# A change to a kernel

A Trainium2 kernel in raw Bass. Each change is traced through the code before it is run; then its result is given, and at the end why.

## The inputs

From the reference program:

~~~python
D_MODEL = 1024
BATCH = 1
SEQ = 256
DEPTH = 1
N_HEADS = 8
HEAD_DIM = 64
ATTN_WIDTH = N_HEADS * HEAD_DIM
CONV_WIDTH = D_MODEL // 2
CONV_KERNEL = 31
MOBA_BLOCK = 256
MOBA_TOPK = 3
Q_CHUNK = 64
D_FF = 4 * D_MODEL
EPS = 1e-6
IN_COLS = 3 * ATTN_WIDTH + 2 * CONV_WIDTH + 2 * D_MODEL
kernel_name = "hybrid_moba_conformer_conv_block"
_drawn_inputs = setup_inputs
def setup_inputs(seed: int = 0) -> dict:
    key = jax.random.key(seed)
    ks = jax.random.split(key, 20)
    n = jax.random.normal
    f = jnp.float32
    return {
        "x": n(ks[0], (BATCH, SEQ, D_MODEL), f),
        "g_mix": 1.0 + 0.02 * n(ks[1], (DEPTH, D_MODEL), f),
        "w_in": n(ks[2], (DEPTH, D_MODEL, IN_COLS), f) * D_MODEL ** -0.5,
        "b_glu": 0.02 * n(ks[3], (DEPTH, 2 * CONV_WIDTH), f),
        "w_dw": n(ks[4], (DEPTH, CONV_KERNEL, CONV_WIDTH), f) * CONV_KERNEL ** -0.5,
        "b_dw": 0.02 * n(ks[5], (DEPTH, CONV_WIDTH), f),
        "ln_g": 1.0 + 0.02 * n(ks[6], (DEPTH, CONV_WIDTH), f),
        "ln_b": 0.02 * n(ks[7], (DEPTH, CONV_WIDTH), f),
        "w_conv_pw": n(ks[8], (DEPTH, CONV_WIDTH, D_MODEL), f) * CONV_WIDTH ** -0.5,
        "b_conv_pw": 0.02 * n(ks[9], (DEPTH, D_MODEL), f),
        "w_attn_up": n(ks[10], (DEPTH, ATTN_WIDTH, D_MODEL), f) * ATTN_WIDTH ** -0.5,
        "w_out": n(ks[11], (DEPTH, D_MODEL, D_MODEL), f) * D_MODEL ** -0.5,
        "g_ffn": 1.0 + 0.02 * n(ks[12], (DEPTH, D_MODEL), f),
        "w_ff1": n(ks[13], (DEPTH, D_MODEL, D_FF), f) * D_MODEL ** -0.5,
        "w_ff2": n(ks[14], (DEPTH, D_FF, D_MODEL), f) * D_FF ** -0.5,
        "g_final": 1.0 + 0.02 * n(ks[15], (D_MODEL,), f),
    }
def setup_inputs(seed=0):
    import zlib
    import numpy as np
    out = dict(_drawn_inputs(seed))
    spreads = {}
    factors = {'g_mix': 6.01,
     'b_glu': 8.0,
     'b_dw': 12.966,
     'ln_g': 26.14,
     'ln_b': 26.5,
     'b_conv_pw': 18.977,
     'g_ffn': 8.832,
     'g_final': 8.102}
    for name, (base, spread) in spreads.items():
        noise = np.random.default_rng([zlib.crc32(name.encode()), seed]).standard_normal(out[name].shape)
        drawn = base * np.exp(spread * noise) if base else spread * noise
        out[name] = __import__('jax').numpy.asarray(drawn.astype(out[name].dtype))
    for name, factor in factors.items():
        out[name] = (out[name] * factor).astype(out[name].dtype)
    return out
~~~

## The kernel

This version passes the check below. Parts that the changes do not touch are left out, as marked.

~~~python
from contextlib import ExitStack
import concourse.bass as bass
from concourse import mybir
P = 128
T = 256
TT = T // P
D = 1024
KD = D // P
HEADS, HD = 8, 64
A = HEADS * HD
C = D // 2
CC = C // P
TAPS = 31
F = 4 * D
W = 512
HK = 4
# ... lines 17 to 19 left out
SLOTS = 4
# ... lines 21 to 25 left out
ORDER = [3, 4, 0, 1, 2, 5, 6, 7, 8]
UG, Q, K, V, GA, GC = 1, 2, 3, 4, 5, 7
U_ATTN = 2 * len(ORDER)
U_CONV = U_ATTN + 2
# ... lines 30 to 32 left out
U_LOOP = U_FF + 2
U_LAST = U_LOOP + 4 * (FB - 1)
UNITS = U_LAST + 2
assert U_LOOP % SLOTS == 0
# ... lines 37 to 54 stand in the diff
ALU = mybir.AluOpType
ACT = mybir.ActivationFunctionType
AX = mybir.AxisListType
V_BGLU, V_BDW, V_LNG, V_LNB, V_GFFN = 0, 8, 12, 16, 20
VROWS = 28
DW_ROWS = 112
def conv_share(step):
    first = sum(CONV_AT[m] for m in CONV_AT if m < step)
    return range(first, first + CONV_AT.get(step, 0))
def conv_before(m):
    tap, c = CONV[m]
    return CONV.index((tap - 1, c)) if tap > 1 else None
def build(nc, x, g_mix, w_in, b_glu, w_dw, b_dw, ln_g, ln_b, w_conv_pw, b_conv_pw,
# ... lines 68 to 75 left out
    wff2_v = w_ff2.rearrange("l (f c p) n -> (l f) p c n", p=P, c=HK)
    def unit_source(n):
        if n < U_ATTN:
            b, half = divmod(n, 2)
            rows = win_v[:, HK * half:HK * half + HK]
            return rows[:, :, ORDER[b] * W:ORDER[b] * W + W]
# ... lines 82 to 85 left out
        if n < U_FF:
            half, col = divmod(n - U_OUT, 2)
            return wout_v[:, HK * half:HK * half + HK, col * W:col * W + W]
        return wff1_v[:, HK * (n - U_FF):HK * (n - U_FF) + HK, 0:W]
    def glu_source(n, part):
        b, half = divmod(n, 2)
        col = (ORDER[0] + part) * W + b * W // 2
        return win_v[:, HK * half:HK * half + HK, col:col + W // 2]
    with ExitStack() as ctx:
        def sb(name, shape, dt=F32):
            return ctx.enter_context(nc.sbuf_tensor(name, shape, dt))
        def sem(name):
            return ctx.enter_context(nc.semaphore(name))
# ... lines 99 to 112 stand in the diff
        o_t = sb("o_t", [P, CC, T])
        PAD = TAPS - 1
        z = sb("z", [P, CC, PAD + T])
        conv = sb("conv", [P, CC, T])
        zn = sb("zn", [P, TT, C])
        gmix = sb("gmix", [P, KD])
        vec = sb("vec", [P, VROWS])
        dw = sb("dw", [P, TAPS * CC])
# ... lines 121 to 129 left out
        rstd = sb("rstd", [P, 3 + TT, TT])
# ... lines 131 to 137 left out
        psums = sb("psums", [P, PAIRS, 4])
        rinv = sb("rinv", [P, PAIRS, 4])
        root = sb("root", [P, 1])
        gmix_rows = o_t[0:KD, 2, 0:P]
# ... lines 142 to 147 stand in the diff
        ps = ctx.enter_context(nc.psum_tensor("ps", [P, 8, W], F32))
        TB, SB0 = 4, 6
        def x_chunk(k):
            bank = (4, 5, 2, 2, 3, 3, 7, 7)[k]
            return ps[:, bank, k % 2 * T:k % 2 * T + T]
        def tile_chunks(bank, t):
            return ps[:, bank + t, :].rearrange("p (c t) -> p c t", c=4)
        def o_pair():
            return ps[:, TB + 1, T:2 * T]
        def chunks(bank):
            return ps[:, bank:bank + 2, :].rearrange("p b n -> p (b n)").rearrange("p (c t) -> p c t", c=4)
        raw_full = [sem(f"raw_full{i}") for i in range(SLOTS)]
        x_full = [sem(f"x_full{t}") for t in range(TT)]
        first_parts = [sem(f"first_parts{part}") for part in range(2)]
# ... lines 162 to 183 left out
        used = sem("used")
# ... lines 185 to 188 left out
        vec_made = sem("vec_made")
# ... lines 190 to 194 left out
        rstd_made = sem("rstd_made")
        evac = sem("evac")
        gate_made = sem("gate_made")
        glu_tr = sem("glu_tr")
        glu_sig = sem("glu_sig")
# ... lines 200 to 205 stand in the diff
        zn_tr = sem("zn_tr")
        silu_sig = sem("silu_sig")
        silu_lin = sem("silu_lin")
# ... lines 209 to 217 stand in the diff
        masked = sem("masked")
        max_made = sem("max_made")
        nbias_made = sem("nbias_made")
        exp_made = sem("exp_made")
# ... lines 222 to 261 left out
        def _(sp):
            def load(n, source):
                if n >= SLOTS:
                    sp.wait_ge(lo_made, n - SLOTS + 1)
                sp.dma_start(raw[:, n % SLOTS], source).then_inc(raw_full[n % SLOTS], 16)
            def load_halves(n, rows, full):
                for part in range(2):
                    sp.dma_start(raw[:, n, rows, part * W // 2:(part + 1) * W // 2],
                                 glu_source(n, part)[:, rows]).then_inc(full, 16)
            for t in range(TT):
                sp.dma_start(res[:, t], x_v[:, t]).then_inc(x_full[t], 16)
            for part in range(2):
                sp.dma_start(raw[:, 0, 0, part * W // 2:(part + 1) * W // 2],
                             glu_source(0, part)[:, 0]).then_inc(first_parts[part], 16)
# ... lines 276 to 284 left out
            load_halves(3, slice(2, HK), raw_full[3])
            for n in range(4, U_LOOP):
                load(n, unit_source(n))
                if n == 8:
                    sp.dma_start(bias_bc[:], b_conv_pw.to_broadcast([P, D])).then_inc(bias_full, 16)
                if n == U_LOOP - 1:
                    sp.wait_ge(bias_set, 2 * TT)
                    sp.dma_start(gfin_bc[:], g_final.rearrange("(a d) -> a d", a=1).to_broadcast([P, D])).then_inc(bc_full, 16)
            with sp.Fori(0, FB - 1) as i:
                for j in range(4):
                    if j < 2:
                        source = wff1_v[:, HK * j:HK * j + HK, bass.ds(i * W + W, W)]
                    else:
                        source = wff2_v[bass.ds(i, 1), :, :, (j - 2) * W:(j - 1) * W].rearrange("f p c n -> p (f c) n")
                    sp.wait_ge(lo_made, i * 4 + (U_LOOP + j - SLOTS + 1))
# ... lines 300 to 307 left out
        def _(pool):
# ... lines 309 to 318 left out
            pool.wait_ge(ident_made, 1)
            pool.wait_ge(const_made, 3)
            def inverse_root(k, source, count):
                pool.wait_ge(ms_made, count)
# ... lines 323 to 328 stand in the diff
        def _(act):
            act.dma_start(gmix_rows, g_mix.rearrange("l (c p) -> (l c) p", p=P)).then_inc(gmix_full, 16)
            for row, v in ((V_BGLU, b_glu), (V_BDW, b_dw), (V_LNG, ln_g), (V_LNB, ln_b), (V_GFFN, g_ffn)):
                rows = v.shape[1] // P
                act.dma_start(o_t[row:row + rows, 0, 0:P], v.rearrange("l (c p) -> (l c) p", p=P)).then_inc(vec_full, 16)
            def high(n):
                act.wait_ge(raw_full[n % SLOTS], raw_count(n))
                if n >= SLOTS:
                    act.wait_ge(used, n - SLOTS + 1)
                part = slice(0, HK) if n > 3 else slice(2, HK)
                nc.scalar.copy(w_hi[:, n % SLOTS, part], raw[:, n % SLOTS, part]).then_inc(hi_made, 1)
            act.wait_ge(zero_made, 1)
            nc.scalar.activation(first_sig[:], zero_b[:, 0:1], ACT.Sigmoid)
            def square_input(t):
                nc.scalar.activation(nat[:, t], res[:, t], ACT.Square, accum_out=sq_sum[:, 0, t:t + 1]).then_inc(sq_made, 1)
            act.wait_ge(gmix_tr, 1)
            nc.scalar.copy(gmix[:], ps[:, SB0, 0:KD]).then_inc(gmix_made, 1)
            act.wait_ge(gmix_made, 1)
            for pair in range(4):
                for k in (2 * pair, 2 * pair + 1):
                    act.wait_ge(x_tr, 1 if k == 0 else pair + 2)
                    nc.scalar.activation(a_hi[:, k], x_chunk(k), ACT.Copy, scale=gmix[:, k:k + 1]).then_inc(xt_hi, 1)
                if pair == 0:
                    act.wait_ge(first_full, 32)
                    nc.scalar.copy(w_hi[:, 0, 1], raw[:, 0, 1]).then_inc(first_hi[1], 1)
                if pair == 1:
                    high(0)
                if pair == 2:
                    act.wait_ge(second_full, 32)
                    nc.scalar.copy(w_hi[:, 1, 0:2], raw[:, 1, 0:2]).then_inc(second_hi, 1)
            high(1)
            act.wait_ge(third_full, 32)
            nc.scalar.copy(w_hi[:, 2, 0:2], raw[:, 2, 0:2]).then_inc(third_hi, 1)
# ... lines 362 to 366 left out
            act.wait_ge(fourth_full, 32)
            nc.scalar.copy(w_hi[:, 3, 0:2], raw[:, 3, 0:2]).then_inc(fourth_hi, 1)
            def queries_out():
# ... lines 370 to 387 stand in the diff
                    g, col = divmod(b - GA, 2)
                    dst, fn = gates[:, g, :, col * W:col * W + W], ACT.Sigmoid
                for t in range(TT):
# ... lines 391 to 398 stand in the diff
                    nc.scalar.activation(probs[:, 256 * h:256 * h + 256], ps[:, SB0 + h, 0:256], ACT.Exp,
                                         bias=nbias[:, p, h:h + 1], scale=q_scale[:, 1:2], accum_out=psums[:, p, h:h + 1])
                for h in range(2):
                    last = nc.scalar.activation(probs[:, 512 + 128 * h:640 + 128 * h], ps[:, SB0 + h, 256:384],
                                                ACT.Exp, bias=nbias[:, p, 2 + h:3 + h], scale=q_scale[:, 0:1],
                                                accum_out=psums[:, p, 2 + h:3 + h])
                last.then_inc(exp_made, 1)
            def normalise(p):
                act.wait_ge(rinv_made, p + 1)
                act.wait_ge(exp_made, p + 1)
                for h in range(2):
                    part = probs[:, 256 * h:256 * h + 256]
                    nc.scalar.activation(part, part, ACT.Copy, scale=rinv[:, p, h:h + 1])
                for h in range(2):
                    part = probs[:, 512 + 128 * h:640 + 128 * h]
                    last = nc.scalar.activation(part, part, ACT.Copy, scale=rinv[:, p, 2 + h:3 + h])
                last.then_inc(norm_made, 1)
            def o_out(p):
                act.wait_ge(pv_done, p + 1)
                nc.scalar.copy(o_t[:, p], o_pair()).then_inc(ot_made, 1)
            def probs_out(p):
                act.wait_ge(p_tr, p + 1)
# ... lines 421 to 426 stand in the diff
                    act.wait_ge(m_attn, 2 * col + t + 1)
                    nc.scalar.copy(ps[:, 2 * (1 - col) + t], bias_bc[:, col * W:col * W + W]).then_inc(bias_set, 1)
            for n in range(U_LOOP):
                if n == U_ATTN + 1:
                    set_bias(0)
                if n == S_VEC:
                    take(0)
                    act.wait_ge(vec_tr, 1)
                    nc.scalar.copy(vec[:], ps[:, SB0, P:P + VROWS]).then_inc(vec_made, 1)
                    act.wait_ge(dw_tr, 1)
                    nc.scalar.copy(dw[:], ps[:, SB0 + 1, P:P + TAPS * CC]).then_inc(vec_made, 1)
# ... lines 438 to 440 left out
                if n in GLU_AT:
                    act.wait_ge(vec_made, 1)
                    for c in (2 * GLU_AT[n], 2 * GLU_AT[n] + 1):
                        act.wait_ge(glu_tr, c + 1)
                        nc.scalar.activation(conv[:, c], ps[:, TB + c, T:2 * T], ACT.Sigmoid,
                                             bias=vec[:, V_BGLU + CC + c:V_BGLU + CC + c + 1]).then_inc(glu_sig, 1)
                    high(n + AHEAD)
                    act.wait_ge(vec_made, 2)
                    act.wait_ge(const_made, 4)
                    for c in (2 * GLU_AT[n], 2 * GLU_AT[n] + 1):
                        act.wait_ge(z_made, c + 1)
                        nc.scalar.activation(conv[:, c], z[:, c, 0:T], ACT.Identity, scale=dw[:, c:c + 1],
# ... lines 453 to 461 stand in the diff
                if S_ATT + 2 <= n < S_ATT + 2 + PAIRS:
                    o_out(n - S_ATT - 2)
                if S_ATT + 1 <= n <= S_ATT + PAIRS:
# ... lines 465 to 467 left out
                    normalise(n - S_ATT)
                if n == S_ATT + PAIRS - 1:
                    take(GA)
# ... lines 471 to 477 stand in the diff
                    act.wait_ge(ot_made, PAIRS)
                    nc.scalar.copy(b_hi[:, 0:CC], o_t[:]).then_inc(o_hi, 1)
                if n == S_SILU:
                    for c in range(CC):
                        act.wait_ge(zn_tr, 1)
                        nc.scalar.activation(conv[:, c], chunks(SB0)[:, c], ACT.Sigmoid, bias=vec[:, V_LNB + c:V_LNB + c + 1],
                                             scale=vec[:, V_LNG + c:V_LNG + c + 1]).then_inc(silu_sig, 1)
                    for half in range(2):
                        act.wait_ge(silu_made, half + 1)
                        pair = slice(2 * half, 2 * half + 2)
                        nc.scalar.copy(b_hi[:, CC + 2 * half:CC + 2 * half + 2], silu_x[:, pair]).then_inc(cz_hi, 1)
                if n in (U_CONV + 1, U_OUT):
                    col, bank = n - U_CONV - 1, (TB, SB0)[n - U_CONV - 1]
                    for t in range(TT):
                        act.wait_ge(m_tr, 2 * col + t + 1)
                        nc.scalar.copy(a_hi[:, 4 * col:4 * col + 4, t * P:t * P + P], tile_chunks(bank, t)).then_inc(m_hi, 1)
                if n in (U_OUT + 3, U_FF):
                    half = 0 if n == U_OUT + 3 else 1
                    act.wait_ge(h_tr, half + 1)
                    for c in range(4):
                        k = 4 * half + c
                        nc.scalar.activation(b_hi[:, k], chunks(2 - 2 * half)[:, c], ACT.Copy,
                                             scale=vec[:, V_GFFN + k:V_GFFN + k + 1]).then_inc(h_hi, 1)
                if n == U_FF:
                    for t in range(TT):
                        nc.scalar.activation(nat[:, t], res[:, t], ACT.Square,
                                             accum_out=sq_sum[:, 1, t:t + 1]).then_inc(sq_made, 1)
            def cross_out(blocks, units):
                for half in range(2):
                    if half == 0:
                        act.wait_ge(ff1_half, blocks)
                    else:
                        act.wait_ge(used, units)
                    nc.scalar.copy(hid[:, 2 * half:2 * half + 2],
                                   ps[:, TB + 2 * half:TB + 2 * half + 2, T:2 * T]).then_inc(cross_made, 1)
            def hidden_high(dst, blocks):
                act.wait_ge(square_made, blocks)
                nc.scalar.copy(dst[:, 0:4], hid_sq).then_inc(f_hi, 1)
            act.wait_ge(sq_made, 2 * TT)
            act.wait_ge(ms_made, 3)
            act.wait_ge(h_lo, KD)
            for t in range(TT):
                for col in range(2):
                    nc.scalar.activation(ps[:, 2 * t + col], res[:, t, col * W:col * W + W], ACT.Copy,
                                         scale=ms[:, 1, t:t + 1]).then_inc(sums_set, 1)
            cross_out(1, U_LOOP)
            with act.Fori(0, FB - 1) as i:
                for j in range(4):
                    slot = (j + AHEAD_LOOP) % SLOTS
                    act.wait_ge(raw_full[slot], i * 16 + raw_count(U_LOOP + j + AHEAD_LOOP))
                    act.wait_ge(used, i * 4 + (U_LOOP + j + AHEAD_LOOP - SLOTS + 1))
                    nc.scalar.copy(w_hi[:, slot], raw[:, slot]).then_inc(hi_made, 1)
                    if j == 0:
                        act.wait_ge(used, i * 4 + U_LOOP)
# ... lines 532 to 536 left out
            act.wait_ge(used, U_LAST)
            act.wait_ge(sum_made, 2 * FB)
            nc.scalar.copy(ps[:, TB, 0:T], ps[:, 3, T:W]).then_inc(last_moved, 1)
# ... lines 540 to 544 left out
            def last_root():
                act.wait_ge(sq_made, 2 * TT + 5)
                act.wait_ge(mean_part, 3)
                nc.scalar.activation(root[:], sq_sum[:, 2, 4:5], ACT.Sqrt, bias=sq_sum[:, 1, 3:4],
                                     scale=1.0 / D).then_inc(root_made, 1)
            def scaled_out(t, at):
                act.wait_ge(rstd_made, 3 + t)
                act.wait_ge(y_scaled, 2 + 3 * t)
                nc.scalar.activation(res[:, t, at:D], gates[:, 0, t, at:D], ACT.Copy,
                                     scale=rstd[:, 3 + t, 0:1]).then_inc(out_made_act, 1)
# ... lines 555 to 566 left out
        def _(dve):
# ... lines 568 to 572 left out
            def low_pair(n, pair, made):
                part = slice(2 * pair, 2 * pair + 2)
                nc.vector.tensor_tensor(w_lo[:, n, part], raw[:, n, part], w_hi[:, n, part].bitcast(F32),
                                        ALU.subtract).then_inc(made, 1)
            for part in range(2):
                cols = slice(part * W // 2, (part + 1) * W // 2)
                dve.wait_ge(first_parts[part], 16)
                nc.vector.tensor_copy(w_hi[:, 0, 0, cols], raw[:, 0, 0, cols]).then_inc(first_hi[0], 1)
# ... lines 581 to 606 left out
            nc.vector.tensor_scalar(ms[:, 0], sq_sum[:, 0, 0:TT], 1.0 / D, EPS, ALU.mult, ALU.add).then_inc(ms_made, 1)
# ... lines 608 to 611 left out
            def conv_products(step):
                for m in conv_share(step):
                    tap, c = CONV[m]
                    if tap == 1:
                        dve.wait_ge(conv_first, c + 1)
                    else:
                        dve.wait_ge(conv_step, conv_before(m) + 1)
                    w = tap * CC + c
                    nc.vector.scalar_tensor_tensor(out=conv[:, c], in0=z[:, c, tap:tap + T], scalar=dw[:, w:w + 1],
                                                   in1=conv[:, c], op0=ALU.mult, op1=ALU.add).then_inc(conv_step, 1)
            def row_max(p):
                dve.wait_ge(scored, p + 1)
                dve.wait_ge(mask_made, 1)
                diagonals = ps[:, SB0:SB0 + 2, P:3 * P]
                nc.vector.tensor_tensor(diagonals, diagonals, mask[:].rearrange("p (h s) k -> p h (s k)", h=1).to_broadcast([P, 2, 2 * P]),
                                        ALU.add).then_inc(masked, 1)
                dve.wait_ge(masked, p + 1)
                nc.vector.tensor_reduce(smax[:, p, 0:2], ps[:, SB0:SB0 + 2, 0:256], AX.X,
                                        ALU.max).then_inc(max_made, 1)
                nc.vector.tensor_reduce(smax[:, p, 2:4], ps[:, SB0:SB0 + 2, 256:384], AX.X,
# ... lines 632 to 637 stand in the diff
            def tile_products(n, t):
                if t == 0:
                    dve.wait_ge(tile_done, n - U_CONV + 1)
                else:
                    dve.wait_ge(used, n + 1)
            for n in range(U_LOOP):
                if n in GLU_AT:
                    dve.wait_ge(vec_made, 2)
                    for c in (2 * GLU_AT[n], 2 * GLU_AT[n] + 1):
                        dve.wait_ge(glu_sig, c + 1)
                        nc.vector.scalar_tensor_tensor(out=z[:, c, PAD:PAD + T], in0=ps[:, TB + c, 0:T],
                                                       scalar=vec[:, V_BGLU + c:V_BGLU + c + 1], in1=conv[:, c],
                                                       op0=ALU.add, op1=ALU.mult).then_inc(z_made, 1)
                    dve.wait_ge(z_made, 2 * GLU_AT[n] + 2)
                    dve.wait_ge(const_made, 4)
                if n == S_QSCALE:
                    dve.wait_ge(rstd_made, 1)
                    nc.vector.tensor_scalar(q_scale[:], rstd[:, 0, 0:TT], SCALE, None, ALU.mult).then_inc(q_scaled, 1)
                    for at, t in ((0, 1), (2, 0)):
                        nc.vector.tensor_scalar(q_neg[:, at:at + 2], rstd[:, 0, t:t + 1].to_broadcast([P, 2]), -SCALE, None,
                                                ALU.mult).then_inc(q_scaled, 1)
                if n == S_ATT:
# ... lines 660 to 665 stand in the diff
                        nc.vector.bn_stats(stats[:, t], ps[:, TB + t]).then_inc(ln_chain, 1)
                    dve.wait_ge(ln_chain, TT)
                    for t in range(TT):
                        last = nc.vector.bn_aggr(mean_var[:, t], stats[:, t])
                    last.then_inc(zn_made, 1)
                    dve.wait_ge(zn_made, 1)
                    nc.vector.tensor_scalar(ln_var[:], mean_var[:, :, 1], EPS, None, ALU.add).then_inc(ms_made, 1)
                    dve.wait_ge(rstd_made, 2)
                    for t in range(TT):
                        nc.vector.tensor_scalar(zn[:, t], ps[:, TB + t], mean_var[:, t, 0:1], rstd[:, 1, t:t + 1],
                                                ALU.subtract, ALU.mult).then_inc(zn_made, 1)
                if n == S_SILU:
                    dve.wait_ge(zn_tr, 1)
                    for half in range(2):
                        dve.wait_ge(silu_sig, 2 * half + 2)
                        for c in (2 * half, 2 * half + 1):
                            nc.vector.tensor_scalar(silu_x[:, c], chunks(SB0)[:, c], vec[:, V_LNG + c:V_LNG + c + 1],
                                                    vec[:, V_LNB + c:V_LNB + c + 1], ALU.mult, ALU.add).then_inc(silu_lin, 1)
                        dve.wait_ge(silu_lin, 2 * half + 2)
                        pair = slice(2 * half, 2 * half + 2)
                        nc.vector.tensor_tensor(silu_x[:, pair], silu_x[:, pair], conv[:, pair], ALU.mult).then_inc(silu_made, 1)
                    for half in range(2):
                        pair = slice(2 * half, 2 * half + 2)
                        dve.wait_ge(cz_hi, half + 1)
                        nc.vector.tensor_tensor(b_lo[:, CC + 2 * half:CC + 2 * half + 2], silu_x[:, pair],
                                                b_hi[:, CC + 2 * half:CC + 2 * half + 2].bitcast(F32),
                                                ALU.subtract).then_inc(cz_lo, 1)
# ... lines 693 to 699 stand in the diff
                                                gates[:, 0, t, col * W:col * W + W], ALU.mult).then_inc(m_attn, 1)
                if n in (U_CONV + 1, U_OUT):
                    col, bank = n - U_CONV - 1, (TB, SB0)[n - U_CONV - 1]
                    for t in range(TT):
                        dve.wait_ge(m_hi, 2 * col + t + 1)
                        tok = slice(t * P, t * P + P)
                        nc.vector.tensor_tensor(a_lo[:, 4 * col:4 * col + 4, tok], tile_chunks(bank, t),
                                                a_hi[:, 4 * col:4 * col + 4, tok].bitcast(F32),
                                                ALU.subtract).then_inc(m_lo, 1)
                if n in (U_CONV, U_CONV + 1):
                    col = n - U_CONV
                    dve.wait_ge(m_attn, 2 * col + 2)
                    for t in range(TT):
                        tile_products(n, t)
                        g = gates[:, 1, t, col * W:col * W + W]
                        nc.vector.tensor_tensor(g, ps[:, 2 * (1 - col) + t], g, ALU.mult).then_inc(m_conv, 1)
                        dve.wait_ge(m_conv, 2 * col + t + 1)
                        part = nat[:, t, col * W:col * W + W]
                        nc.vector.tensor_tensor(part, part, gates[:, 1, t, col * W:col * W + W], ALU.add).then_inc(merged, 1)
                if n in (U_OUT + 3, U_FF):
                    half = 0 if n == U_OUT + 3 else 1
                    for c in range(4):
                        k = 4 * half + c
                        dve.wait_ge(h_hi, k // 2 * 2 + 2)
                        nc.vector.scalar_tensor_tensor(out=b_lo[:, k], in0=chunks(2 - 2 * half)[:, c],
                                                       scalar=vec[:, V_GFFN + k:V_GFFN + k + 1],
                                                       in1=b_hi[:, k].bitcast(F32), op0=ALU.mult,
                                                       op1=ALU.subtract).then_inc(h_lo, 1)
                if n in (U_OUT + 2, U_OUT + 3):
                    col = n - U_OUT - 2
                    for t in range(TT):
                        tile_products(n, t)
                        part = res[:, t, col * W:col * W + W]
                        nc.vector.tensor_tensor(part, ps[:, 2 * (1 - col) + t], part, ALU.add).then_inc(res2, 1)
                if n == U_FF:
                    dve.wait_ge(sq_made, 2 * TT)
# ... lines 736 to 741 stand in the diff
                    low(n + AHEAD)
                if S_ATT <= n < S_ATT + PAIRS:
                    inverse(n - S_ATT)
                if n != S_OLO:
                    conv_products(n)
                if n == S_OLO:
                    dve.wait_ge(o_hi, 1)
                    nc.vector.tensor_tensor(b_lo[:, 0:CC], o_t[:], b_hi[:, 0:CC].bitcast(F32),
                                            ALU.subtract).then_inc(o_lo, 1)
            def hidden_sum(crosses):
                for half in range(2):
                    pair = slice(2 * half, 2 * half + 2)
                    dve.wait_ge(cross_made, crosses + (half + 1))
                    nc.vector.tensor_tensor(hid[:, pair], ps[:, TB + 2 * half:TB + 2 * half + 2, 0:T], hid[:, pair],
                                            ALU.add).then_inc(sum_made, 1)
            def hidden_square(blocks):
                dve.wait_ge(sum_made, blocks * 2)
                nc.vector.scalar_tensor_tensor(out=hid_sq, in0=hid, scalar=0.0, in1=hid, op0=ALU.max,
                                               op1=ALU.mult).then_inc(square_made, 1)
# ... lines 761 to 765 left out
            with dve.Fori(0, FB - 1) as i:
                for j in range(4):
                    slot = (j + AHEAD_LOOP) % SLOTS
                    dve.wait_ge(hi_made, i * 4 + (U_LOOP + j + AHEAD_LOOP + 1))
                    nc.vector.tensor_tensor(w_lo[:, slot], raw[:, slot], w_hi[:, slot].bitcast(F32),
                                            ALU.subtract).then_inc(lo_made, 1)
                    if j == 0:
                        hidden_low(a_hi, a_lo, i + 1)
# ... lines 774 to 780 left out
            def scale_gain(count, t, part, sums):
                dve.wait_ge(sq_made, 2 * TT + count)
                nc.vector.scalar_tensor_tensor(out=gates[:, 0, t, part], in0=sums, scalar=rsq[:, t:t + 1],
                                               in1=gfin_bc[:, part], op0=ALU.mult, op1=ALU.mult).then_inc(y_scaled, 1)
            def first_mean(count, t):
                dve.wait_ge(sq_made, 2 * TT + count)
                nc.vector.tensor_scalar(sq_sum[:, 1, 2 + t:3 + t], sq_sum[:, 2, count - 1:count], 1.0 / D, EPS,
                                        ALU.mult, ALU.add).then_inc(mean_part, 1)
# ... lines 789 to 793 left out
            def final_scale(t):
                dve.wait_ge(rstd_made, 3 + t)
                for tile, low, high in SCALED:
                    if tile == t:
                        nc.vector.tensor_scalar(res[:, t, low:high], gates[:, 0, t, low:high], rstd[:, 3 + t, 0:1], None,
                                                ALU.mult).then_inc(out_made, 1)
# ... lines 800 to 812 left out
            nc.vector.reciprocal(rstd[:, 4, 0:1], root[:]).then_inc(rstd_made, 1)
            final_scale(1)
        @block.tensor
        def _(pe):
            def transpose(dst, src):
                return nc.tensor.transpose(dst, src, ident[0:src.shape[0], 0:src.shape[0]])
            def transpose_chunks(bank, source):
                for c in range(4):
                    for t in range(TT):
                        last = transpose(chunks(bank)[:, c, t * P:t * P + P], source(t, c))
                return last
            def products(slot, k, hi, lo, bank, t, start, stop, seeded=False):
                dst = ps[:, bank]
# ... lines 826 to 832 left out
            def unit(n, hi, lo, first, bank, start, stop, between=None, place=HK - 1, tiles=False,
# ... lines 834 to 843 left out
                last.then_inc(used, 1)
# ... lines 845 to 849 left out
            transpose(ps[:, SB0, 0:KD], gmix_rows).then_inc(gmix_tr, 1)
# ... lines 851 to 858 left out
            transpose(ps[:, SB0, P:P + VROWS], vec_rows).then_inc(vec_tr, 1)
# ... lines 860 to 887 left out
            last.then_inc(used, 1)
# ... lines 889 to 895 left out
            pe.wait_ge(xt_lo, KD)
# ... lines 897 to 902 left out
            last.then_inc(used, 1)
            def scores(p):
                for s, at, keys in ((1, 0, 256), (0, 256, 128)):
                    for h in range(2):
                        rows = slice(HD * h, HD * h + HD)
                        last = nc.tensor.matmul(ps[:, SB0 + h, at:at + keys], qk_t[rows, 0, p, s * P:s * P + P],
                                                qk_t[rows, 1, p, 0:keys], start=True, stop=True)
# ... lines 910 to 921 left out
            def values(p):
                pe.wait_ge(pt_made, p + 1)
                if p:
                    pe.wait_ge(ot_made, p)
                for kb in range(2):
                    for h in range(2):
                        head = slice(HD * (2 * p + h), HD * (2 * p + h) + HD)
                        at = 3 * h * P + 2 * P * kb
                        last = nc.tensor.matmul(o_pair()[HD * h:HD * h + HD, kb * P:T], v_nat[:, kb, head],
                                                probs_t[:, at:at + T - kb * P], start=kb == 0, stop=kb == 1)
                last.then_inc(pv_done, 1)
# ... lines 933 to 987 stand in the diff
                    if n > S_ATT:
                        pe.wait_ge(exp_made, n - S_ATT)
                    scores(n - S_ATT)
                if S_ATT + 1 <= n <= S_ATT + PAIRS:
                    probs_transposed(n - S_ATT - 1)
# ... lines 993 to 999 stand in the diff
                            last = transpose(ps[:, TB + t, c * P:c * P + P], conv[:, c, t * P:t * P + P])
                    last.then_inc(conv_tr, 1)
            def zn_transposed():
                pe.wait_ge(zn_made, 1 + TT)
                transpose_chunks(SB0, lambda t, c: zn[:, t, c * P:c * P + P]).then_inc(zn_tr, 1)
            def merged_transposed(col, bank):
                for t in range(TT):
                    pe.wait_ge(merged, 2 * col + t + 1)
                    for c in range(4):
                        last = transpose(tile_chunks(bank, t)[:, c], nat[:, t, col * W + c * P:col * W + c * P + P])
                    last.then_inc(m_tr, 1)
            def res_transposed(col):
                pe.wait_ge(res2, 2 * col + 2)
                for c in range(4):
                    for t in range(TT):
                        last = nc.tensor.matmul(chunks(2 - 2 * col)[:, c, t * P:t * P + P],
                                                res[:, t, col * W + c * P:col * W + c * P + P], ident[:], is_transpose=True,
                                                start=c % 2 == 0 and t == 0, stop=c % 2 == 1 and t == 1)
# ... lines 1018 to 1024 stand in the diff
                pe.wait_ge(bias_set, 2 * col + 2)
                pe.wait_ge(cz_lo, 2)
                unit(U_CONV + col, b_hi, b_lo, CC, lambda t: 2 * (1 - col) + t, False, True,
                     (lambda: merged_transposed(0, TB)) if col == 1 else None, tiles=True, seeded=True)
            for half in range(2):
                for col in range(2):
# ... lines 1031 to 1035 left out
                    unit(U_OUT + 2 * half + col, a_hi, a_lo, HK * half, lambda t: 2 * (1 - col) + t, half == 0, half == 1,
                         ((lambda: merged_transposed(1, SB0)) if half == 0 and col == 0 else
                          (lambda: res_transposed(0)) if half == 1 and col == 1 else None),
                         place=1 if half == 1 else HK - 1, tiles=True)
            def up(slot, j, between=None, place=1, sums=None, groups=(range(4),)):
                for group in groups:
                    for c in group:
                        cols = slice(c * P, c * P + P)
                        if sums is not None and c % 2 == 0:
                            pe.wait_ge(sum_made, sums + (c // 2 + 1))
                        for k in range(HK):
                            kk = HK * j + k
                            nc.tensor.matmul(ps[:, TB + c], w_hi[:, slot, k, cols], b_both[:, kk].rearrange("p a t -> p (a t)"),
                                             start=kk == 0, stop=False)
                        if c == place and between is not None:
                            between()
                    for c in group:
                        cols = slice(c * P, c * P + P)
                        for k in range(HK):
                            kk = HK * j + k
                            last = nc.tensor.matmul(ps[:, TB + c, 0:T], w_lo[:, slot, k, cols], b_hi[:, kk],
                                                    start=False, stop=kk == KD - 1)
                        if j == 1 and c == 1:
                            last.then_inc(ff1_half, 1)
                last.then_inc(used, 1)
            for half in range(2):
                pe.wait_ge(h_lo, 4 * half + 4)
                weights(U_FF + half)
                up((U_FF + half) % SLOTS, half, (lambda: res_transposed(1)) if half == 0 else None,
                   groups=(range(4),) if half == 0 else (range(2), range(2, 4)))
            def hidden_block(i, first):
                for j in range(4):
# ... lines 1068 to 1079 left out
                    last.then_inc(used, 1)
# ... lines 1081 to 1118 left out
~~~

## The check

Each version is built for the chip and then run in the instruction-level simulator with its race detector on. The run must end, and the outputs must be finite and agree with the reference within bounds. A version can fail by a data race, a semaphore race, a deadlock, NaN or inf, wrong values, a read of memory that it has not written, or a refusal by the build. The simulator fills memory that was never written with NaN and refuses most reads of bytes that still belong to an earlier tile.

## Change 1, to the kernel above

~~~diff
--- before.py
+++ after.py
@@ -37,18 +37,23 @@
 S_VEC = 1
 GLU_AT = {2: 0, 4: 1}
 Q_BANKS = (0, 1, 4, 5)
-S_QSCALE, S_KT = 6, 8
+S_QSCALE, S_QSUM, S_KSUM = 6, 6, 8
+K_BANKS = (2, 3, 6, 7)
+S_ROW = 3
 S_ATT = 9
 PAIRS = HEADS // 2
 S_OLO = S_ATT + 6
 S_GATE = 14
+S_PART = 16
 S_LN = 16
 S_SILU = U_ATTN
 CONV = [(tap, c) for tap in range(1, 10) for c in (0, 1)]
 CONV += [(tap, c) for tap in range(1, 10) for c in (2, 3)]
-CONV += [(tap, c) for tap in range(10, TAPS) for c in range(4)]
-CONV_AT = {2: 6, 3: 12, 4: 9, 5: 9, 6: 9, 7: 7, 8: 6, 9: 5, 10: 8, 11: 11, 12: 12, 13: 11, 14: 10, 15: 5}
-assert len(CONV) == sum(CONV_AT.values()) == (TAPS - 1) * 4
+TAPS_ACT = {5: (26,), 6: (27,), 7: (28, 29), 8: (30,)}
+TAPS_DVE = TAPS - sum(len(taps) for taps in TAPS_ACT.values())
+CONV += [(tap, c) for tap in range(10, TAPS_DVE) for c in range(4)]
+CONV_AT = {2: 6, 3: 12, 4: 9, 5: 9, 6: 6, 7: 7, 8: 2, 9: 3, 10: 6, 11: 9, 12: 10, 13: 9, 14: 7, 15: 5}
+assert len(CONV) == sum(CONV_AT.values()) == (TAPS_DVE - 1) * 4
 F32 = mybir.dt.float32
 F32R = mybir.dt.float32r
 BF16 = mybir.dt.bfloat16
@@ -99,14 +104,15 @@
         raw = sb("raw", [P, SLOTS, HK, W])
         w_hi = sb("w_hi", [P, SLOTS, HK, W], F32R)
         w_lo = sb("w_lo", [P, SLOTS, HK, W], F32R)
-        a_hi = sb("a_hi", [P, KD, T], F32R)
-        a_lo = sb("a_lo", [P, KD, T], F32R)
+        a_both = sb("a_both", [P, KD, 2, T], F32R)
+        a_hi, a_lo = a_both[:, :, 0], a_both[:, :, 1]
         b_both = sb("b_both", [P, KD, 2, T], F32R)
         b_hi, b_lo = b_both[:, :, 0], b_both[:, :, 1]
         res = sb("res", [P, TT, D])
         nat = sb("nat", [P, TT, D])
         gates = sb("gates", [P, 2, TT, D])
         v_nat = sb("v_nat", [P, TT, A])
+        rstd_row = sb("rstd_row", [P, T])
         qk_t = sb("qk_t", [P, 2, CC, T])
         probs = sb("probs", [P, 768])
         probs_t = sb("probs_t", [P, 768])
@@ -142,6 +148,8 @@
         vec_rows = o_t[0:VROWS, 0, 0:P]
         dw_rows = o_t[0:TAPS * CC, 1, 0:P]
         bias_bc = gfin_bc
+        tap_out = (gates[:, 1, 0].rearrange("p (c t) -> p c t", c=CC), gates[:, 1, 1].rearrange("p (c t) -> p c t", c=CC))
+        conv_part = zn[:].rearrange("p t c -> p (t c)").rearrange("p (c t) -> p c t", c=CC)
         hid = nat[:, 0, :].rearrange("p (c t) -> p c t", c=4)
         hid_sq = nat[:, 1, :].rearrange("p (c t) -> p c t", c=4)
         silu_x = zn[:, :, :].rearrange("p t c -> p (t c)").rearrange("p (c t) -> p c t", c=CC)
@@ -200,6 +208,10 @@
         z_made = sem("z_made")
         conv_first = sem("conv_first")
         conv_step = sem("conv_step")
+        part_first = sem("part_first")
+        tap_made = sem("tap_made")
+        tap_added = sem("tap_added")
+        conv_made = sem("conv_made")
         conv_tr = sem("conv_tr")
         ln_chain = sem("ln_chain")
         zn_made = sem("zn_made")
@@ -209,9 +221,13 @@
         silu_made = sem("silu_made")
         cz_hi = sem("cz_hi")
         cz_lo = sem("cz_lo")
+        q_cross = sem("q_cross")
         q_made = sem("q_made")
         q_scaled = sem("q_scaled")
-        k_tr = sem("k_tr")
+        row_tr = sem("row_tr")
+        row_made = sem("row_made")
+        k_cross = sem("k_cross")
+        k_sum = sem("k_sum")
         k_made = sem("k_made")
         mask_made = sem("mask_made")
         scored = sem("scored")
@@ -323,6 +339,12 @@
                 n = source.shape[1]
                 nc.gpsimd.tensor_tensor(rstd[:, k, 0:n], source, half_neg[:, 0:n], ALU.pow).then_inc(rstd_made, 1)
             inverse_root(0, ms[:, 0], 1)
+            pool.wait_ge(part_first, CC)
+            for i in range(1, TAPS - TAPS_DVE):
+                pool.wait_ge(tap_made, CC * i)
+                if i > 1:
+                    pool.wait_ge(tap_added, 16 * (i - 1))
+                nc.gpsimd.dma_start(conv_part, tap_out[i % 2], accum_op=ALU.add).then_inc(tap_added, 16)
             inverse_root(1, ln_var[:], 2)
             inverse_root(3, ms[:, 2, 0:1], 4)
         @block.scalar
@@ -370,18 +392,16 @@
                 act.wait_ge(used, 2 * Q + 2)
                 for half in range(2):
                     bank = Q_BANKS[2 * half]
-                    nc.scalar.copy(qk_t[:, 0, 2 * half:2 * half + 2], ps[:, bank:bank + 2, 0:T]).then_inc(q_made, 1)
+                    nc.scalar.copy(qk_t[:, 0, 2 * half:2 * half + 2], ps[:, bank:bank + 2, T:2 * T]).then_inc(q_cross, 1)
             def take(b):
                 bank = 2 * (b % 2)
                 act.wait_ge(used, 2 * b + 2)
                 if b == 0:
                     act.wait_ge(rstd_made, 1)
-                if b == K:
-                    act.wait_ge(glu_tr, CC)
                 if b == GA:
                     dst, fn = gates[:, 0, :, 0:W], ACT.Copy
-                elif b < 2 or b == K:
-                    dst, fn = nat[:, :, (b % 2) * W:(b % 2) * W + W], ACT.Copy
+                elif b < 2:
+                    dst, fn = nat[:, :, b * W:b * W + W], ACT.Copy
                 elif b == V:
                     dst, fn = v_nat[:], ACT.Copy
                 else:
@@ -391,8 +411,10 @@
                     last = nc.scalar.activation(dst[:, t], ps[:, bank + t], fn, scale=rstd[:, 0, t:t + 1])
                 last.then_inc(evac, 1)
             def keys_out():
-                act.wait_ge(k_tr, 1)
-                nc.scalar.copy(qk_t[:, 1], chunks(SB0)).then_inc(k_made, 1)
+                act.wait_ge(used, 2 * K + 2)
+                for half in range(2):
+                    bank = K_BANKS[2 * half]
+                    nc.scalar.copy(qk_t[:, 1, 2 * half:2 * half + 2], ps[:, bank:bank + 2, T:2 * T]).then_inc(k_cross, 1)
             def exps(p):
                 act.wait_ge(nbias_made, p + 1)
                 for h in range(2):
@@ -421,6 +443,17 @@
                 if p:
                     act.wait_ge(pv_done, p)
                 nc.scalar.copy(probs_t[:], ps[:, TB:TB + 2, :].rearrange("p b n -> p (b n)")[:, 0:768]).then_inc(pt_made, 1)
+            def tap_products(step):
+                for tap in TAPS_ACT.get(step, ()):
+                    act.wait_ge(z_made, CC)
+                    i = tap - TAPS_DVE
+                    if i > 2:
+                        act.wait_ge(tap_added, 16 * (i - 2))
+                    for c in range(CC):
+                        w = tap * CC + c
+                        dst = tap_out[i % 2][:, c] if i else conv_part[:, c]
+                        nc.scalar.activation(dst, z[:, c, tap:tap + T], ACT.Copy,
+                                             scale=dw[:, w:w + 1]).then_inc(tap_made if i else part_first, 1)
             def set_bias(col):
                 act.wait_ge(bias_full, 16)
                 for t in range(TT):
@@ -453,9 +486,13 @@
                                              bias=vec[:, V_BDW + c:V_BDW + c + 1]).then_inc(conv_first, 1)
                 if n == U_CONV:
                     set_bias(1)
-                if n == S_KT:
+                tap_products(n)
+                if n == S_ROW:
+                    act.wait_ge(row_tr, 1)
+                    nc.scalar.copy(rstd_row[:], ps[:, SB0, 0:T]).then_inc(row_made, 1)
+                if n == 2 * K + 1:
                     keys_out()
-                if n == 2 * Q + 1:
+                elif n == 2 * Q + 1:
                     queries_out()
                 elif n < U_ATTN and n % 2 == 1 and 0 < n // 2 < GA:
                     take(n // 2)
@@ -471,7 +508,7 @@
                 if n < U_ATTN and n % 2 == 1 and n // 2 > GA:
                     take(n // 2)
                 if n == S_GATE:
-                    act.wait_ge(evac, GA)
+                    act.wait_ge(evac, GA - 1)
                     part = gates[:, 0, :, 0:W]
                     nc.scalar.activation(part, part, ACT.Sigmoid).then_inc(gate_made, 1)
                 if n == S_OLO:
@@ -632,6 +669,24 @@
                                         ALU.max).then_inc(max_made, 1)
                 dve.wait_ge(max_made, 2 * p + 2)
                 nc.vector.tensor_tensor(nbias[:, p], smax[:, p], q_neg[:], ALU.mult).then_inc(nbias_made, 1)
+            def queries_sum():
+                for half in range(2):
+                    bank = Q_BANKS[2 * half]
+                    dve.wait_ge(q_cross, half + 1)
+                    part = qk_t[:, 0, 2 * half:2 * half + 2]
+                    nc.vector.tensor_tensor(part, ps[:, bank:bank + 2, 0:T], part, ALU.add).then_inc(q_made, 1)
+            def keys_sum():
+                dve.wait_ge(row_made, 1)
+                row = rstd_row[:].rearrange("p (c t) -> p c t", c=1).to_broadcast([P, 2, T])
+                for half in range(2):
+                    bank = K_BANKS[2 * half]
+                    dve.wait_ge(k_cross, half + 1)
+                    part = qk_t[:, 1, 2 * half:2 * half + 2]
+                    nc.vector.tensor_tensor(part, ps[:, bank:bank + 2, 0:T], part, ALU.add).then_inc(k_sum, 1)
+                for half in range(2):
+                    dve.wait_ge(k_sum, half + 1)
+                    part = qk_t[:, 1, 2 * half:2 * half + 2]
+                    nc.vector.tensor_tensor(part, part, row, ALU.mult).then_inc(k_made, 1)
             def inverse(p):
                 dve.wait_ge(exp_made, p + 1)
                 nc.vector.reciprocal(rinv[:, p], psums[:, p]).then_inc(rinv_made, 1)
@@ -660,6 +715,10 @@
                     dve.wait_ge(q_scaled, 3)
                 if S_ATT <= n < S_ATT + PAIRS:
                     row_max(n - S_ATT)
+                if n == S_PART:
+                    dve.wait_ge(tap_added, 16 * (TAPS - TAPS_DVE - 1))
+                    dve.wait_ge(conv_step, (TAPS_DVE - 1) * CC)
+                    nc.vector.tensor_tensor(conv[:], conv[:], conv_part, ALU.add).then_inc(conv_made, 1)
                 if n == S_LN:
                     dve.wait_ge(conv_tr, 1)
                     for t in range(TT):
@@ -693,7 +752,7 @@
                 if n in (U_ATTN, U_ATTN + 1):
                     col = n - U_ATTN
                     dve.wait_ge(used, n + 1)
-                    dve.wait_ge(evac, len(ORDER) - 1)
+                    dve.wait_ge(evac, len(ORDER) - 2)
                     dve.wait_ge(gate_made, 1)
                     for t in range(TT):
                         nc.vector.tensor_tensor(nat[:, t, col * W:col * W + W], ps[:, 2 * (1 - col) + t],
@@ -736,6 +795,10 @@
                     nc.vector.tensor_scalar(ms[:, 1], sq_sum[:, 1, 0:TT], 1.0 / D, EPS, ALU.mult, ALU.add).then_inc(ms_made, 1)
                     dve.wait_ge(ms_made, 3)
                     nc.vector.reciprocal(rsq[:], ms[:, 1]).then_inc(rsq_made, 1)
+                if n == S_QSUM:
+                    queries_sum()
+                if n == S_KSUM:
+                    keys_sum()
                 if n == S_OLO:
                     conv_products(n)
                 if n and n + AHEAD < U_LOOP + AHEAD_LOOP:
@@ -933,55 +996,66 @@
             def glu_transposed(hb):
                 pe.wait_ge(vec_made, 2)
                 pe.wait_ge(evac, hb + 1)
+                if hb == 1:
+                    pe.wait_ge(row_made, 1)
                 for c in (2 * hb, 2 * hb + 1):
                     for part in range(2):
                         for t in range(TT):
                             col = hb * W + part * (W // 2) + c % 2 * P
                             last = transpose(ps[:, TB + c, part * T + t * P:part * T + t * P + P], nat[:, t, col:col + P])
                     last.then_inc(glu_tr, 1)
-            def queries(n):
+            def turned(n, banks):
                 weights(n)
                 for c in range(CC):
                     if n == 2 * Q and c == 2:
                         pe.wait_ge(z_made, 2)
+                    if n == 2 * K and c == 2:
+                        pe.wait_ge(z_made, CC)
                     cols = slice(c * P, c * P + P)
                     for k in range(HK):
                         kk = HK * (n % 2) + k
-                        dst = ps[:, Q_BANKS[c], 0:T]
-                        nc.tensor.matmul(dst, w_hi[:, n % SLOTS, k, cols], a_lo[:, kk], start=kk == 0, stop=False)
-                        nc.tensor.matmul(dst, w_hi[:, n % SLOTS, k, cols], a_hi[:, kk], start=False, stop=False)
-                        last = nc.tensor.matmul(dst, w_lo[:, n % SLOTS, k, cols], a_hi[:, kk], start=False,
-                                                stop=kk == KD - 1)
+                        nc.tensor.matmul(ps[:, banks[c]], w_hi[:, n % SLOTS, k, cols],
+                                         a_both[:, kk].rearrange("p a t -> p (a t)"), start=kk == 0, stop=False)
+                    for k in range(HK):
+                        kk = HK * (n % 2) + k
+                        last = nc.tensor.matmul(ps[:, banks[c], 0:T], w_lo[:, n % SLOTS, k, cols], a_hi[:, kk],
+                                                start=False, stop=kk == KD - 1)
                     if n == 2 * Q and c == 1:
                         glu_transposed(GLU_AT[n])
                 last.then_inc(used, 1)
             for n in range(1, U_ATTN):
                 b, half = divmod(n, 2)
-                if half == 0 and b >= 2:
-                    pe.wait_ge(evac, b - 1 if b <= V - 1 else b - 2)
+                if half == 0 and b in (Q, K):
+                    pe.wait_ge(evac, b - 1)
+                if n == 2 * GA:
+                    pe.wait_ge(k_made, 2)
+                if half == 0 and b > GA:
+                    pe.wait_ge(evac, b - 3)
                 if n == 2 * V:
                     pe.wait_ge(q_made, 2)
                 if n == 2:
                     pe.wait_ge(third_lo, 1)
                 if n == 3:
                     pe.wait_ge(fourth_lo, 1)
-                if b == Q:
-                    queries(n)
+                if b in (Q, K):
+                    turned(n, Q_BANKS if b == Q else K_BANKS)
                 elif n > 1:
                     unit(n, a_hi, a_lo, HK * half, lambda t: 2 * (b % 2) + t, half == 0, half == 1,
                          (lambda: glu_transposed(GLU_AT[n])) if n in GLU_AT else None)
                 if n == S_VEC:
                     pe.wait_ge(dw_full, 16 * 2)
                     transpose(ps[:, SB0 + 1, P:P + TAPS * CC], dw_rows).then_inc(dw_tr, 1)
-                if n == S_KT:
-                    pe.wait_ge(evac, K)
-                    pe.wait_ge(z_made, CC)
-                    transpose_chunks(SB0, lambda t, c: nat[:, t, W + c * P:W + c * P + P]).then_inc(k_tr, 1)
+                if n == S_ROW:
+                    pe.wait_ge(rstd_made, 1)
+                    pe.wait_ge(vec_made, 1)
+                    for t in range(TT):
+                        last = transpose(ps[:, SB0, t * P:t * P + P], rstd[:, 0, t:t + 1].to_broadcast([P, P]))
+                    last.then_inc(row_tr, 1)
                 if n == S_ATT:
-                    pe.wait_ge(k_made, 1)
+                    pe.wait_ge(k_made, 2)
                     pe.wait_ge(q_made, 2)
                 if n == S_ATT + 2:
-                    pe.wait_ge(evac, V)
+                    pe.wait_ge(evac, V - 1)
                 if n == S_ATT + PAIRS - 1:
                     values(n - S_ATT - 2)
                 if S_ATT <= n < S_ATT + PAIRS:
@@ -993,7 +1067,7 @@
                 if S_ATT + 2 <= n < S_ATT + 2 + PAIRS and n != S_ATT + PAIRS - 1:
                     values(n - S_ATT - 2)
                 if n == S_LN:
-                    pe.wait_ge(conv_step, (TAPS - 1) * CC)
+                    pe.wait_ge(conv_made, 1)
                     pe.wait_ge(ot_made, PAIRS)
                     for t in range(TT):
                         for c in range(CC):
@@ -1018,7 +1092,7 @@
                 last.then_inc(h_tr, 1)
             for col in range(2):
                 pe.wait_ge(o_lo, 1)
-                pe.wait_ge(evac, len(ORDER) - 2 + col)
+                pe.wait_ge(evac, len(ORDER) - 3 + col)
                 unit(U_ATTN + col, b_hi, b_lo, 0, lambda t: 2 * (1 - col) + t, True, True,
                      zn_transposed if U_ATTN + col == S_SILU else None)
             for col in range(2):
~~~

### Trace

1. Diff hunks in order.
- Constants: S_QSUM=6, S_KSUM=8, K_BANKS (2,3,6,7), S_ROW=3, S_PART=16. Taps 26 to 30 go to ScalarE at steps 5, 6, 7, 7, 8, and TAPS_DVE=26.
- `a_both` replaces a_hi and a_lo. `rstd_row` adds 1 KiB per partition.
- `tap_out` aliases gates[:,1,0] and gates[:,1,1]. `conv_part` aliases zn.
- New semaphores: part_first, tap_made, tap_added, conv_made, q_cross, row_tr, row_made, k_cross, k_sum.
- Pool: four accumulating DMAs into conv_part.
- ScalarE: queries_out and keys_out copy the upper bank halves. take loses K. tap_products and the row copy are added, and the S_GATE count drops.
- VectorE: queries_sum, keys_sum, and the S_PART add. The evac count drops.
- TensorE: `turned`, the row transpose, new evac and k_made waits, and conv_made.

2. Counts. CONV has 18+18+16*4=100 entries. CONV_AT sums 6,18,27,36,42,49,51,54,60,69,79,88,95,100. (26-1)*4=100, so the assert holds. `conv_step` reaches 100 by step 15, ahead of the S_PART wait for `(TAPS_DVE - 1) * CC`.

3. evac renumbering. K no longer increments it. Takes: b=0→1, 1→2, V→3, GA→4, 6→5, 7→6, 8→7. For n=12 (b=6, banks 0,1) the wait is 3, which is V. For n=14 it is 4, which is GA. For n=16 it is 5, which is b=6. The attention-up units wait for 6 and 7, S_GATE waits for 4, VectorE for 7, and S_ATT+2 for 3. Each names the right evacuation.

4. Were the banks of Q and K free? Q starts at n=4 with evac>=1, freeing banks 0,1. For c=2, `pe.wait_ge(z_made, 2)` frees banks 4,5, both halves, because z_made follows glu_sig. K at n=6 waits for evac 2, freeing banks 2,3, and z_made 4, freeing 6,7. V at n=8 overwrites 0,1 after q_made 2. GA at n=10 overwrites 2,3 after k_made 2. Scores at n=9 use 6,7 after k_made 2.

5. Arithmetic of `turned`. The first product fills 512 columns with w_hi·a_hi and w_hi·a_lo, start at kk==0 only. The second adds w_lo·a_hi into 0:T. One group exists per bank, and the start covers the whole bank, so the written bits are set in both halves. ScalarE copies T:2T and VectorE adds 0:T after `q_cross`/`k_cross`, for the same bank pair, while ScalarE moves to the other pair. One PSUM input each, so the sums are legal.

6. rstd row. At n=3 TensorE transposes a broadcast column into bank 6, 0:256, giving dst[m,i]=rstd[i]. `vec_made` 1 covers the earlier vec read of that bank. The write of glu half 1 into bank 6 waits for `row_made` 1, which ScalarE gives at n=3. keys_sum waits for row_made before the multiply, and both k_sum waits precede it. No cycle appears: TensorE n=4 needs ScalarE n=3, which needs TensorE n=3.

7. Tap loop. i=0 (tap 26) writes conv_part after z_made 4; tap 30 reads z 30:286, the full row length 286. i=1 goes to tap_out[1], i=2 to tap_out[0], i=3 to tap_out[1] after tap_added 16, i=4 to tap_out[0] after 32. Pool waits for tap_made 4, 8, 12, 16 and, for i>1, for 16, 32, 48 of tap_added. The accumulating DMAs are therefore one at a time; the Trainium skill's page "DMA: Bandwidth & Descriptors" requires exactly this wait and allows accumulate from GpSimd. conv_part is read by VectorE at tap_added 64 and zn is rewritten only later. That side closes.

8. Who next writes the DMA sources? gates[:,1] is also the destination of `take(7)` and `take(8)`. For b=7, divmod(2,2) gives g=1, col=0, so ScalarE at n=15 writes gates[:,1,t,0:512] for t=0,1. Those bytes are half of tap_out[0] and half of tap_out[1].

9. Does anything order this write behind DMA i=3 (source tap_out[1]) and DMA i=4 (source tap_out[0])? ScalarE's last tap_added wait is 32, at step 8, which covers DMAs 1 and 2 only. take(7) waits for `used` 16, which is unit 15. TensorE up to unit 15 waits for evac, k_made, q_made and the attention semaphores; `conv_made` is waited for only in step 16, after unit 16. VectorE waits for tap_added 64 only at S_PART=16.

10. Could weight staging carry the order? high(n+AHEAD) at n=15 needs raw slots freed by a VectorE low for unit 15+AHEAD-4, issued at VectorE step 11, before S_PART. Pool's next product, rstd_made 2, follows ms_made 2 in step 16. Lines left out of ScalarE's loop are unchanged and cannot name tap_added, a new semaphore. For VectorE, everything that follows a tap_added wait is in step 16 or later. No chain exists.

11. take(8) at n=17 is different: it waits for used 18, and unit 17 follows TensorE's conv_made wait, which follows tap_added 64. Only take(7) is exposed. The completion of these DMAs is given here by `tap_added`, so for ScalarE a DMA issued around step 8 counts as still reading until ScalarE has waited, directly or through a chain, for 48 or 64.

12. Space and build. rstd_row adds 1 KiB; a_both is the same size as before. The complete sum cannot be formed from the printed lines. The broadcast operands are ordinary stride-0 reads.

13. Weighing. Banks, counts and sums close. The one open place is a write-after-read: ScalarE's take(7) into gates[:,1,:,0:512] against the reads of accumulating DMAs 3 and 4, with no semaphore path. In time the DMAs probably finish several units earlier, so values would likely survive, but a detector working from ordering should report it. The forecast is a data race.

Verdict before the run: it fails with a data race (chance of passing: 24 in 100).

### Result

The version failed with a data race.

~~~text
RaceCondition: Single-core race (core 0)
WRITE(gates) without proper synchronization with prior op READ(gates) that updates tap_added to 64, but this WRITE only waited on tap_added >= 32. The prior op is SDMA packets on SWDGE queue 0 (qPoolDynamic) engines 0,1,2,3,4,5,6,7,8,9,10,11,12,13,14,15 (#3 on engine 0).
Prior Instruction I-208 :  PL DMACopy wait:S[tap_added]>=48 out=[dt.float32@zn_set:[[1024, 128], [1, 1024]]] in=[dt.float32@gates_set+2048:[[4096, 128], [1, 1024]]] queue=qPoolDynamic mode=Copy oob_is_err=True cce_op=AluOpType.add single_packet=False ant_dge_precooked=False  update:S[tap_added]+=16
Current Instruction I-450 : ACT Activation wait:S[used]>=16 out=[dt.float32@gates_set+2048:[[4096, 128], [1, 512]]] in=[dt.float32@ps_set+1024:[[4096, 128], [1, 512]], 0, dt.float32@rstd_set:[[10, 128], [1, 1]], 0] func=ActivationFunctionType.Sigmoid 
~~~

## Trying a fix

Steps 8 to 11 found this. The `tap_added` 64 read of `gates_set+2048` is accumulating DMA 4 from `tap_out[0]`, I-208. The write I-450 is the sigmoid of `take(7)` for tile 0, which knows only `tap_added>=32`. A repair can make ScalarE wait for 64, which also covers DMA 3 and tile 1.

~~~diff
--- before.py
+++ after.py
@@ -399,4 +399,6 @@
                 if b == 0:
                     act.wait_ge(rstd_made, 1)
+                if b == GC:
+                    act.wait_ge(tap_added, 16 * (TAPS - TAPS_DVE - 1))
                 if b == GA:
                     dst, fn = gates[:, 0, :, 0:W], ACT.Copy
~~~

`GC` is 7, so the first write into `gates[:, 1]` after the taps follows all four DMAs; `take(8)` comes later on ScalarE. The count is 16 * 4 = 64, and DMA 4 needs only ScalarE's step 8, so the wait closes no cycle. Banks and `evac` counts were already consistent. The remaining risk is a later race or a value error that the first report hid, in the new key path or among left-out lines. Chance of passing: 86 in 100.

The patched version passed the check.

The patched version passed, so the wait for 64 ends the reported race and opens no deadlock in the simulator; it was not run on a chip. It cures the fault and keeps the whole change. What it gives up is freedom for `take(7)` to run before the fourth DMA has completed.

## Why change 1 failed

The deciding rule is in the Trainium skill's page "DMA: Bandwidth & Descriptors": a DMA's full semaphore count, and no smaller one, shows it complete, so an engine that next writes its source, with nothing else that orders it after the DMA, needs that count, directly or through a chain. In the printed lines before the change no DMA read `gates[:, 1]`, and `take(GC)` was its first writer, so `used` was enough. The ordering is missing on a chip too; whether the DMA could still be reading at n=15 was not run.

The trace in hindsight. The forecast was right, and by the true cause. Step 9 decided it, after step 8 had found the right bytes. The message confirms the i=4 pair; the i=3 pair of step 9 stands by the same reasoning but is unnamed. Step 10 rests partly on left-out lines of ScalarE, which cannot name the new semaphore. Recounted, 100 for `CONV` and the renumbered `evac` waits of step 3 hold. The patched version adds only one wait and passes, so the simulator raised nothing against the bank, sum and row checks of steps 4 to 6. One detail of step 6 is wrong: in `keys_sum` each multiply follows the `k_sum` wait of its own half, so the second `k_sum` wait comes after the first multiply. Nothing turns on it, since each multiply reads only its own half.

To carry over. When idle parts of a buffer are borrowed as sources for DMAs, find the next writer of those bytes and check that its engine has waited, directly or through a chain, for the full count of every DMA that reads them, or that something else orders it after that DMA. A wait that covers only reuse within the alternating pair leaves the final DMAs open.
